# A change to a kernel

A Trainium2 kernel in Tile. Each change is traced through the code before it is run; then its result is given, and at the end why.

## The inputs

From the reference program:

~~~python
D_MODEL = 2048
BATCH = 1
SEQ = 256
DEPTH = 2
ALPHA = (2.0 * DEPTH) ** 0.25
BETA = (8.0 * DEPTH) ** -0.25
LN_EPS = 1e-5
HEAD_DIM = 64
N_HEADS = D_MODEL // HEAD_DIM
N_KV = N_HEADS // 8
GROUP = N_HEADS // N_KV
WINDOW = 128
BLOCK = 128
QKV_DIM = (N_HEADS + 2 * N_KV) * HEAD_DIM
POOL_WINDOWS = (2, 4, 8, 16)
N_POOL_GROUPS = len(POOL_WINDOWS)
POOL_GC = D_MODEL // N_POOL_GROUPS
N_KEYS = 128
N_EXPERTS = N_KEYS * N_KEYS
PEER_HEADS = 8
PEER_TOPK = 16
PEER_DK = 128
PEER_CHUNK = 128
N_ATTN_LAYERS = (DEPTH + 1) // 2
N_POOL_LAYERS = DEPTH // 2
kernel_name = "hybrid_swa_pool_peer_deepnorm"
_drawn_inputs = setup_inputs
def setup_inputs(seed: int = 0) -> dict:
    key = jax.random.key(seed)
    ks = jax.random.split(key, 14)
    f32 = jnp.float32
    x = jax.random.normal(ks[0], (BATCH, SEQ, D_MODEL), f32)
    w_qkv = jax.random.normal(ks[1], (N_ATTN_LAYERS, D_MODEL, QKV_DIM), f32) * D_MODEL ** -0.5
    col_scale = jnp.concatenate([jnp.ones(((N_HEADS + N_KV) * HEAD_DIM,), f32),
                                 jnp.full((N_KV * HEAD_DIM,), BETA, f32)])
    w_qkv = w_qkv * col_scale
    w_o = jax.random.normal(ks[2], (N_ATTN_LAYERS, N_HEADS * HEAD_DIM, D_MODEL), f32) * (
        (N_HEADS * HEAD_DIM) ** -0.5 * BETA)
    sinks = jax.random.normal(ks[3], (N_ATTN_LAYERS, N_HEADS), f32) * 0.5
    pool_w = jax.random.normal(ks[4], (N_POOL_LAYERS, N_POOL_GROUPS, POOL_GC, POOL_GC), f32) * (
        POOL_GC ** -0.5 * BETA)
    pool_scale = 1.0 + 0.02 * jax.random.normal(ks[5], (N_POOL_LAYERS, D_MODEL), f32)
    ln_gain = 1.0 + 0.02 * jax.random.normal(ks[6], (DEPTH, 2, D_MODEL), f32)
    ln_bias = 0.02 * jax.random.normal(ks[7], (DEPTH, 2, D_MODEL), f32)
    peer_w_query = jax.random.normal(ks[8], (DEPTH, D_MODEL, PEER_HEADS * 2 * PEER_DK), f32) * D_MODEL ** -0.5
    peer_sub_keys = jax.random.normal(ks[9], (DEPTH, PEER_HEADS, 2, N_KEYS, PEER_DK), f32) * PEER_DK ** -0.5
    peer_u = jax.random.normal(ks[10], (DEPTH, N_EXPERTS, D_MODEL), f32) * D_MODEL ** -0.5
    peer_v = jax.random.normal(ks[11], (DEPTH, N_EXPERTS, D_MODEL), f32) * (PEER_HEADS ** -0.5 * BETA)
    return {"x": x, "attn_w_qkv": w_qkv, "attn_w_o": w_o, "attn_sinks": sinks,
            "pool_w": pool_w, "pool_scale": pool_scale, "ln_gain": ln_gain, "ln_bias": ln_bias,
            "peer_w_query": peer_w_query, "peer_sub_keys": peer_sub_keys,
            "peer_u": peer_u, "peer_v": peer_v}
def setup_inputs(seed=0):
    import zlib
    import numpy as np
    out = dict(_drawn_inputs(seed))
    spreads = {}
    factors = {'attn_sinks': 6.853, 'pool_scale': 18.957}
    for name, (base, spread) in spreads.items():
        noise = np.random.default_rng([zlib.crc32(name.encode()), seed]).standard_normal(out[name].shape)
        drawn = base * np.exp(spread * noise) if base else spread * noise
        out[name] = __import__('jax').numpy.asarray(drawn.astype(out[name].dtype))
    for name, factor in factors.items():
        out[name] = (out[name] * factor).astype(out[name].dtype)
    return out
~~~

## The kernel

This version passes the check below. Parts that the changes do not touch are left out, as marked.

~~~python
import math
from contextlib import ExitStack
import numpy as np
import concourse.bass as bass
import concourse.tile as tile
from concourse import mybir
from concourse._compat import with_exitstack
F32 = mybir.dt.float32
BF = mybir.dt.bfloat16
F32R = mybir.dt.float32r
I32 = mybir.dt.int32
U32 = mybir.dt.uint32
AF = mybir.ActivationFunctionType
OP = mybir.AluOpType
AX = mybir.AxisListType
PSUM = bass.MemoryType.PSUM
D = 2048
T = 256
NCH = D // 128
# ... lines 20 to 22 left out
KEYS = 128
PH = 8
TOPK = 16
SLOTS = PH * TOPK
WINDOWS = (2, 4, 8, 16)
ALPHA = 4.0 ** 0.25
# ... lines 29 to 31 left out
GX = 512
GU = GX
GV = GX
NDU = (D - GU) // 128
NDV = D - GV
GBUFS = 7
# ... lines 38 to 49 stand in the diff
EXT_LEAD = 6
CATCH = 2
ACT_AT = 1
W_AT = 3
HOT_FROM = 4
HOT_PRE = 6
# ... lines 56 to 60 left out
def shape_constants():
# ... lines 62 to 70 left out
    src = np.arange(256)[:, None]
    t = np.arange(256)[None, :]
    for g, w in enumerate(WINDOWS):
        cnt = np.minimum(t + 1, w)
        m = np.where((src <= t) & (src > t - w), 1.0 / cnt, 0.0) - (src == t)
# ... lines 76 to 78 left out
def rows(ap, n, offset=0):
    return bass.AP(tensor=ap.tensor, offset=ap.offset + offset, ap=[[0, 128], [1, n]])
@with_exitstack
def trunk(ctx: ExitStack, tc: tile.TileContext, I, out):
    nc = tc.nc
    sync, act, dve, pool, pe = nc.sync, nc.scalar, nc.vector, nc.gpsimd, nc.tensor
    cst = ctx.enter_context(tc.tile_pool(name="cst", bufs=1))
    state = ctx.enter_context(tc.tile_pool(name="state", bufs=1))
    sm = ctx.enter_context(tc.tile_pool(name="sm", bufs=1))
    gp = ctx.enter_context(tc.tile_pool(name="gp", bufs=GBUFS))
    blk = ctx.enter_context(tc.tile_pool(name="blk", bufs=2))
    dd = ctx.enter_context(tc.tile_pool(name="dd", bufs=1))
    xrp = ctx.enter_context(tc.tile_pool(name="xrp", bufs=1))
    dram = ctx.enter_context(tc.tile_pool(name="dram", bufs=1, space=bass.MemoryType.DRAM))
    ps = ctx.enter_context(tc.tile_pool(name="ps", bufs=2, space=PSUM))
    ctx.enter_context(tc.manual_schedule())
    xg = [state.tile([128, GX], F32, name=f"xg{c}") for c in range(2)]
    xr = [None, None]
    x_dram = dram.tile([2, 128, D - GX], F32, name="x_dram")
    def xr_tiles():
        for c in range(2):
            xr[c] = xrp.tile([128, D - GX], F32, name=f"xr{c}", tag=f"xr{c}")
    def X(c, lo, hi):
        return xg[c][:, lo:hi] if hi <= GX else xr[c][:, lo - GX:hi - GX]
# ... lines 103 to 109 left out
    def ps_g(*shape):
        return ps.tile([128, *shape], F32, name="psg", tag="g", bufs=2)
    def ps_m(*shape):
        return ps.tile([128, *shape], F32, name="psm", tag="m", bufs=4)
    def ps_s(*shape):
        return ps.tile([128, *shape], F32, name="pss", tag="s", bufs=2)
    def d_tile(k, *shape, dt=F32):
        return dd.tile([128, *shape], dt, name=f"d{k}", tag=f"d{k}")
    def g_tile(*shape):
        return gp.tile([128, *shape], F32, name="gt", tag="g")
    ident = cst.tile([128, 128], F32, name="ident")
# ... lines 121 to 123 left out
    lnT = cst.tile([128, 2, 2, NCH], F32, name="lnT")
    identb = cst.tile([128, 128], BF, name="identb")
    def load_consts():
        C = I["consts"]
        act.dma_start(ident, C[:, C_ID:C_ID + 128])
        act.dma_start(iota, C[:, C_IO:C_IO + 128])
        act.dma_start(pidx, C[:, C_PI:C_PI + 1])
        act.dma_start(lnT.rearrange("p a b d -> p (a b d)"), I["ln_cols"])
        dve.tensor_copy(identb, ident)
        dve.tensor_scalar(npidx, pidx, -1.0, None, op0=OP.mult)
    def flat(t):
        return t.rearrange("p a b -> p (a b)")
    def ln_stats():
        return [sm.tile([128, 4, 6], F32, name=f"st{c}", tag=f"st{c}") for c in range(2)]
    def ln_scales(st):
        mv = sm.tile([128, 2, 2], F32, name="mv", tag="mv")
        for c in range(2):
            dve.bn_aggr(mv[:, c, :], st[c])
        v = sm.tile([128, 2], F32, name="v", tag="lnv")
        dve.tensor_scalar(v, mv[:, :, 1], EPS, None, op0=OP.add)
        r = sm.tile([128, 2], F32, name="r", tag="lnr")
        act.activation(r, v, AF.Sqrt)
        dve.reciprocal(r, r)
        q = sm.tile([128, 2], F32, name="q", tag="lnq")
        dve.tensor_tensor(q, r, r, op=OP.mult)
# ... lines 149 to 172 stand in the diff
        parts = []
# ... lines 174 to 179 stand in the diff
                    for c in range(2):
                        pe.transpose(pt[:, i, c * 128:(c + 1) * 128], X(c, (n + i) * 128, (n + i + 1) * 128), ident)
                for i in range(2):
                    if t is None:
                        u = gp.tile([128, 2, T], F32R, name="xq", tag="g")
                        hi, lo = u[:, 0], u[:, 1]
                    else:
                        hi, lo = t[:, 0, i], t[:, 1, i]
                    g, b = (lnT[:, l, k, n + i:n + i + 1] for k in range(2))
                    act.activation(hi, pt[:, i], AF.Identity, bias=b, scale=g)
                    dve.tensor_scalar(full[:, n + i], pt[:, i], g, b, op0=OP.mult, op1=OP.add)
                    dve.tensor_tensor(lo, full[:, n + i], hi.bitcast(F32), op=OP.subtract)
                    parts.append((hi, lo))
            return parts[d]
        def token_major(k):
            for c in range(2):
                xs = X(c, k * 512, (k + 1) * 512)
                for j, op in enumerate((OP.mult, OP.add)):
                    dve.tensor_tensor(xs, xs, rows_gb[:, j, k * 512:(k + 1) * 512], op=op)
        return chunk, token_major
    def gb_loader(l, s):
        tiles = {}
        def load(k):
            gb = [g_tile(512) for _ in range(2)]
            o = ((l * 2 + s) * D) + k * 512
            sync.dma_start(gb[0], rows(I["ln_gain"], 512, o))
            sync.dma_start(gb[1], rows(I["ln_bias"], 512, o))
            tiles[k] = gb
        def get(k):
            if k not in tiles:
                load(k)
            return tiles[k]
        get.load = load
        return get
    def residual(c, lo, hi, other):
        xs = X(c, lo, hi)
        dve.scalar_tensor_tensor(xs, xs, ALPHA, other, op0=OP.mult, op1=OP.add)
    def split(raw, hi, lo, eng):
        act.copy(hi, raw)
        eng.tensor_tensor(lo, raw, hi.bitcast(F32), op=OP.subtract)
        return hi, lo
    def part(pair, *sl):
        return pair[0][sl], pair[1][sl]
    def matmul3(o, a, b, start, stop):
        pe.matmul(o, a[0], b[0], start=start, stop=False, skip_group_check=True)
        pe.matmul(o, a[0], b[1], start=False, stop=False, skip_group_check=True)
        pe.matmul(o, a[1], b[0], start=False, stop=stop, skip_group_check=True)
    class Pieces:
        def __init__(self, n, fetch, ahead):
            self.n, self.fetch, self.ahead, self.raw, self.parts = n, fetch, ahead, [], []
        def load(self, upto):
            while len(self.raw) < min(upto, self.n):
                self.raw.append(self.fetch(len(self.raw)))
        def split(self, upto, eng):
            self.load(upto)
            while len(self.parts) < min(upto, self.n):
                k = len(self.parts)
                hi, lo = (blk.tile([128, SLOT], F32R, name=q, tag=q, bufs=3) for q in ("hi", "lo"))
                self.parts.append(split(self.raw[k], hi, lo, eng))
                self.load(k + self.ahead)
        def get(self, k, eng=dve):
            self.split(k + LEAD, eng)
            return self.parts[k]
    def weight_pieces(blocks):
        def fetch(k):
            slot = carve(8 * (k // 4 % NW), 4, 512)
            if k % 4 == 0:
                sync.dma_start(flat(slot), blocks[k // 4])
# ... lines 248 to 259 stand in the diff
            load_w(upto)
            while len(parts) < min(upto, len(order)):
# ... lines 262 to 288 stand in the diff
        vt = d_tile(1, 2, NKV * HD)
# ... lines 290 to 306 stand in the diff
        act.copy(vt, pv)
        for j in range(2):
            sync.dma_start(kT[64:128, 2 * j, :], kT[0:64, 2 * j, :])
            sync.dma_start(kT[0:64, 2 * j + 1, :], kT[64:128, 2 * j + 1, :])
        def attend(G, qT):
            S = [fr.tile([128, 8, 128 * (n + 1)], F32, name=f"s{n}", tag=f"s{n}") for n in range(2)]
            hold = {}
            def score(n, m0):
                nk = 128 * (n + 1)
                per = 512 // nk
                pq = [ps_s(per, nk) for _ in range(2)]
                for r in range(2):
                    for m in range(per):
                        pe.matmul(pq[r][:, m, :], qT[64 * r:64 * r + 64, m0 + m, n * 128:(n + 1) * 128],
                                  kT[64 * r:64 * r + 64, G, :nk], start=True, stop=True)
                for m in range(per):
                    for r in range(2):
# ... lines 324 to 346 stand in the diff
                return [(h0 + k // nb, k % nb) for k in range(4)]
            def turn(n, h0):
                pp = ps_s(512)
                for k, (h, b) in enumerate(blocks(n, h0)):
                    pe.transpose(pp[:, k * 128:(k + 1) * 128], S[n][:, h, b * 128:(b + 1) * 128], ident)
                pT = g_tile(4, 128)
                hold["n"] = hold.get("n", 0) + 1
                (act.copy if hold["n"] % 2 else dve.tensor_copy)(flat(pT), pp)
                hold[n, h0] = pT
            def value(n, h0):
                if h0 == 0:
                    hold["po", n] = ps_g(4, 128)
                po = hold["po", n]
                for k, (h, b) in enumerate(blocks(n, h0)):
                    m, r = divmod(h, 2)
                    pe.matmul(po[64 * r:64 * r + 64, m, :], vt[:, b, G * HD:(G + 1) * HD], hold[n, h0][:, k, :],
                              start=b == 0, stop=b == n)
                if h0 + 4 // (n + 1) == 8:
                    cols = (slice(None), slice(4 * G, 4 * G + 4), slice(n * 128, (n + 1) * 128))
                    hi = oT[0][cols]
# ... lines 367 to 376 stand in the diff
                for f, *args in todo.pop(0):
                    f(*args)
        todo = []
        for G in range(NKV):
            pq = [ps_m(2, T) for _ in range(2)]
            for d in range(NCH):
                w = next_w(8 + 8 * G + d // 2)
                xc = part(xs[d // 4], slice(None), d % 4)
                for m in range(4):
# ... lines 386 to 409 stand in the diff
        sync.dma_start(flat(wb), I["consts"][:, C_WB:C_END])
        ws.load(8)
        scs = carve(86, 4, 512)
        sync.dma_start(flat(scs), rows(I["pool_scale"], D))
        st = ln_stats()
        reach = 128 + max(WINDOWS)
        def mix(g):
            pair = []
            for h in range(2):
                pm = ps_s(2, T)
                for i in range(2):
                    d = 4 * g + 2 * h + i
                    pe.matmul(pm[:, i, :reach], X(0, d * 128, (d + 1) * 128), wb[:, g, :reach], start=i == 0,
                              stop=False, skip_group_check=True)
                    pe.matmul(pm[:, i, 128:], X(1, d * 128, (d + 1) * 128), wb[:, g, 256:], start=False,
                              stop=True, skip_group_check=True)
                t = d_tile(2 * (g % 2) + h, 2, 2, T, dt=F32R)
                split(pm, t[:, 0], t[:, 1], dve)
                pair.append(t)
            return pair
        nxt = mix(0)
        for g in range(4):
# ... lines 432 to 434 left out
            py = [ps_m(512) for c in range(2)]
# ... lines 436 to 446 left out
    def peer(l, chunk, token_major, ws, w0):
        ut, vt = I[f"ug{l}"], I[f"vg{l}"]
        def pair(name, dt=F32):
            return [sm.tile([128, SLOTS], dt, name=f"{name}{c}", tag=f"{name}{c}") for c in range(2)]
        gate, hg = pair("gate"), pair("hg")
        ij = [sm.tile([128, 2, SLOTS], F32, name=f"ij{c}", tag=f"ij{c}") for c in range(2)]
        bests = [h.rearrange("p (h k) -> p h k", h=PH) for h in pair("best")]
        jb, ei = pair("jb", BF), pair("ei", I32)
        iT, jT, hT = (sm.tile([128, T], F32, name=n, tag=n) for n in ("iT", "jT", "hT"))
        aT = hT
        def small(shape, name, dt=F32, bufs=2):
            return sm.tile([128, *shape], dt, name=name, tag=name, bufs=bufs)
# ... lines 459 to 468 left out
        issued = []
        used = [0]
        acc = [None]
        def issue(most=AHEAD):
            for _ in range(min(most, routed[0] - len(issued), used[0] + AHEAD - len(issued))):
                kind, c, s = queue[len(issued)]
                issued.append(gather(ut, GU, c, s) if kind == "u" else gather(vt, GV, c, s))
        def gathers(upto):
            while used[0] < min(upto, routed[0]):
                n = used[0]
                issue()
                kind, c, s = queue[n]
                t = issued[n]
                if kind == "u":
                    dve.scalar_tensor_tensor(t, t, 1.0, xg[c][:, :GU], op0=OP.mult, op1=OP.mult,
                                             accum_out=hg[c][:, s:s + 1])
                else:
                    if s == 0:
                        two = d_tile(c, 2, GV)
                        acc[0][c] = [two[:, 0], two[:, 1]]
                    a = acc[0][c][s % 2]
                    w = gate[c][:, s:s + 1]
                    if s == 0:
                        act.activation(a, xg[c][:, :GV], AF.Copy, scale=ALPHA)
                    if s == 1:
                        dve.tensor_scalar(a, t, w, None, op0=OP.mult)
                    else:
                        dve.scalar_tensor_tensor(a, t, w, a, op0=OP.mult, op1=OP.add)
                used[0] = n + 1
            issue()
        keys = carve(92, 16, KEYS)
        def top16(items):
            for b, k, src, scr in items:
                dve.max(b[:, 0:8], src)
            for b, k, src, scr in items:
# ... lines 504 to 509 stand in the diff
                dve.max_index(k[:, 8:16], b[:, 8:16], scr)
        def route_scores(G, q2):
            sc = [ps_s(4, KEYS) for c in range(2)]
            for c in range(2):
                for m in range(4):
                    pe.matmul(sc[c][:, m, :], q2[:, m, c * 128:(c + 1) * 128], keys[:, 4 * G + m, :], start=True,
                              stop=True)
# ... lines 517 to 524 stand in the diff
            sv = [r[c][0].rearrange("p (m k) -> p m k", m=4) for c in both]
            si = [r[c][1].bitcast(U32).rearrange("p (m k) -> p m k", m=4) for c in both]
            sif = [r[c][2].rearrange("p (w u k) -> p w u k", w=2, u=2) for c in both]
            pos = [r[c][3][:, :2 * TOPK].bitcast(U32).rearrange("p (u k) -> p u k", u=2) for c in both]
            ab = [r[c][4].bitcast(U32).rearrange("p (w u k) -> p w u k", w=2, u=2) for c in both]
            abf = [r[c][5].rearrange("p (m k) -> p m k", m=4) for c in both]
            s2 = [carve(112 + 2 * c, 4, KEYS) for c in both]
            cand = [carve(116 + 2 * c, 2 * TOPK, TOPK).rearrange("p (u a) b -> p u a b", u=2) for c in both]
# ... lines 533 to 548 stand in the diff
                dve.tensor_scalar(ab[c][:, 1], pos[c], 15, None, op0=OP.bitwise_and)
                dve.tensor_copy(abf[c], ab[c].rearrange("p w u k -> p (w u) k"))
                dve.tensor_tensor(oh[c], abf[c][:, :, :, None].to_broadcast(wide),
                                  iota[:, None, None, :TOPK].to_broadcast(wide), op=OP.is_equal)
# ... lines 553 to 568 stand in the diff
            dve.tensor_tensor(g, g, den[:, :, None].to_broadcast([128, PH, TOPK]), op=OP.mult)
        raws = []
        def raw_tiles():
            raws[:] = [xrp.tile([128, 3, SLOT], F32, name=f"raw{c}", tag=f"xr{c}") for c in range(2)]
        def table_pieces(tab, n, source):
            def fetch(k):
                t = raws[k % 2][:, k // 2 % 3, :]
                sync.dma_start(t, source(tab, k))
                return t
            return Pieces(n, fetch, RAWS)
# ... lines 579 to 593 stand in the diff
                xc = chunk(d)
                w = ws.get(w0 + NCH * G + d, pool)
                if G == 0 and d == 3:
                    sync.dma_start(flat(keys), I["keysT"][l])
                for m in range(4):
                    matmul3(pq[m // 2][:, m % 2, :], part(w, slice(None), slice(m * 128, (m + 1) * 128)), xc,
# ... lines 600 to 605 stand in the diff
                for c in range(2):
                    sync.dma_start(x_dram[c], xr[c])
                raw_tiles()
                u_pieces.load(RAWS)
# ... lines 610 to 625 stand in the diff
            dve.tensor_copy(jb[c], ij[c][:, 1, :])
        n0 = used[0]
# ... lines 628 to 640 stand in the diff
            pj = ps_s(4, 128)
            for u in range(4):
                pe.matmul(pj[:, u, :], identb[:, tt + u:tt + u + 1].to_broadcast([128, 128]), jb[c],
                          start=True, stop=True)
            oj = blk.tile([128, 4, 128], F32, name="oj", tag=("hi", "lo")[t0 // 4 % 2], bufs=3)
            act.activation(oj, pj, AF.Abs, bias=npidx)
            if unfinished:
                ext_r(unfinished.pop())
            unfinished.append(oj)
            return oj
        unfinished = []
        def ext_r(oj):
            act.activation(oj, oj, AF.Relu, bias=1.0, scale=-1.0)
        def ext_b(t0, oj):
            pm = ps_m(4, 128)
            for u in range(4):
                pe.matmul(pm[:, u, :], oj[:, u, :], HA[:, :, t0 + u], start=True, stop=True)
            for u in range(4):
                t = t0 + u
                jk = small((128,), "jk", BF, bufs=4)
                dve.scalar_tensor_tensor(jk, iota, iT[:, t:t + 1], pm[:, u, :], op0=OP.is_equal, op1=OP.mult,
                                         accum_out=hT[:, t:t + 1])
        def activate(c):
            pt = ps_s(128)
            pe.transpose(pt, hT[:, c * 128:(c + 1) * 128], ident)
            dve.tensor_tensor(hg[c], hg[c], pt, op=OP.add)
            act.activation(hg[c], hg[c], AF.Gelu)
        def weights(c):
            dve.tensor_tensor(gate[c], gate[c], hg[c], op=OP.mult)
            pt = ps_s(128)
# ... lines 671 to 709 left out
        n0 = used[0]
# ... lines 711 to 735 left out
        for _ in range(EXT_LEAD - 2):
            ext()
        def hots(upto):
            while len(o) < min(upto, n_grp):
                k = len(o)
                who = HOT_A if k < half else HOT_B
                o[k] = hot(k, "D" + who[k % len(who)])
# ... lines 743 to 756 left out
                place(4 * (k - 1), done)
            if k + WEIGH_AHEAD < n_grp:
                weigh(k + WEIGH_AHEAD, o[k + WEIGH_AHEAD][1])
            hots(k + 1 + HOT_AHEAD)
            catch_up(CATCH)
        place(T - 4, pa)
# ... lines 763 to 800 stand in the diff
        layer_norm(st, gb, after=store if l == 1 else None)
    with tc.tile_pool(name="fr", bufs=1) as fr:
        xr_tiles()
        st = attention(fr)
    HA = ctx.enter_context(tc.tile_pool(name="big", bufs=1)).tile([128, 128, T], F32, name="HA")
    arena[0] = HA.rearrange("p i t -> p (i t)")
    ws = weight_pieces([I["wq"][0, g, :, p * 2048:(p + 1) * 2048] for g in range(4) for p in range(4)])
    ws.load(8)
    peer(0, *mixer_norm(0, st), ws, 0)
    ws = weight_pieces([I["wpool"][g] for g in range(4)] +
                       [I["wq"][1, g, :, p * 2048:(p + 1) * 2048] for g in range(4) for p in range(4)])
    st = pooling(ws)
    peer(1, *mixer_norm(1, st), ws, 16)
def lay_out(inputs):
# ... lines 815 to 818 left out
    xs = a["x"][0]
    w = a["attn_w_qkv"][0]
    r = {
        "consts": shape_constants(),
        "x": xs,
        "xT": xs.T.reshape(NCH, 128, T).transpose(1, 0, 2).reshape(128, -1),
        "wqkv": pack(np.concatenate([w[:, D:], w[:, :D]], axis=1)),
        "wo": pack(a["attn_w_o"][0]),
# ... lines 827 to 843 left out
def kernel(**inputs):
# ... lines 845 to 848 left out
    I = {k: nc.dram_tensor(f"in_{k}", v.shape, mybir.dt.from_np(v.dtype), kind="ExternalInput").ap()
# ... lines 850 to 855 left out
~~~

## The check

Each version is built for the chip and then run in the instruction-level simulator with its race detector on. The run must end, and the outputs must be finite and agree with the reference within bounds. A version can fail by a data race, a semaphore race, a deadlock, NaN or inf, wrong values, a read of memory that it has not written, or a refusal by the build. The simulator fills memory that was never written with NaN and refuses most reads of bytes that still belong to an earlier tile. Tile gives a tile its slot at its first write; tiles of one tag take their slots in the order in which the code first writes them, while other ready work may be reordered; a deadlock over slots is found when the kernel is built. The race detector takes semaphore waits and drains, with what follows from them, as order. Queue order serves between TensorE's matmuls and transposes, except in the row-tile case below; on another engine it does not order a compute instruction's write after an earlier compute instruction's read, whatever the distance. It also counts as data races, when nothing orders them, two engines on one PSUM bank and 32-partition quadrant, reads included; two matmuls from different row tiles of one tiling mode into one bank and quadrant; and two Pool instructions in which different Q7 cores both read or both write the same 16 partitions, the cores being counted from each operand's start partition. A wait on an engine's compute instruction covers its earlier compute instructions. Most reads of SBUF or PSUM bytes last written under another tensor's name are refused, padding included.

## Change 1, to the kernel above

~~~diff
--- before.py
+++ after.py
@@ -38,12 +38,19 @@
 SLOT = 512
 NW = 8
 Q_RAWS = 24
-QGATHER = 0
-QMID = 0
 AHEAD = 6
 RAWS = 6
-PRE = 10
+PRE = 16
+PRE_SOLO = 3
+PRE_WAIT = 0
+PRE_A = "P"
+PRE_B = "PPD"
+ROUTE_AT = 1
 LEAD = 3
+V_TAIL = 3
+V_LAST = 120
+W_DVE = {0, 2, 4, 6}
+W_ALT = 52
 ULATE = 0
 HOT_AHEAD = 5
 EXT_AHEAD = 3
@@ -149,24 +156,24 @@
         dve.tensor_tensor(q, q, v, op=OP.mult)
         dve.tensor_scalar(q, q, -0.5, 1.5, op0=OP.mult, op1=OP.add)
         dve.tensor_tensor(r, r, q, op=OP.mult)
-        return mv[:, :, 0], r
+        mr = sm.tile([128, 1], F32, name="mr", tag="mr")
+        dve.tensor_scalar(mr, mv[:, 1, 0:1], r[:, 1:2], -1.0, op0=OP.mult, op1=OP.mult)
+        return mv[:, :, 0], r, mr
     def layer_norm(st, gb, after=None):
-        m, r = ln_scales(st)
+        m, r, mr = ln_scales(st)
         for k in range(4):
             g_t, b_t = gb(k)
-            for c in range(2):
-                xs = X(c, k * 512, (k + 1) * 512)
-                dve.scalar_tensor_tensor(xs, xs, m[:, c:c + 1], g_t, op0=OP.subtract, op1=OP.mult)
-                dve.scalar_tensor_tensor(xs, xs, r[:, c:c + 1], b_t, op0=OP.mult, op1=OP.add)
+            x0, x1 = (X(c, k * 512, (k + 1) * 512) for c in range(2))
+            act.activation(x1, x1, AF.Identity, bias=mr, scale=r[:, 1:2])
+            dve.scalar_tensor_tensor(x0, x0, m[:, 0:1], g_t, op0=OP.subtract, op1=OP.mult)
+            dve.tensor_tensor(x1, x1, g_t, op=OP.mult)
+            dve.scalar_tensor_tensor(x0, x0, r[:, 0:1], b_t, op0=OP.mult, op1=OP.add)
+            pool.tensor_tensor(x1, x1, b_t, op=OP.add)
             if after:
                 after(k)
     def mixer_norm(l, st):
-        m, r = ln_scales(st)
+        m, r, mr = ln_scales(st)
         rows_gb = carve(112, 2, D)
-        for k in range(4):
-            for c in range(2):
-                xs = X(c, k * 512, (k + 1) * 512)
-                dve.tensor_scalar(xs, xs, m[:, c:c + 1], r[:, c:c + 1], op0=OP.subtract, op1=OP.mult)
         sync.dma_start(rows_gb[:, 0], rows(I["ln_gain"], D, l * 2 * D))
         sync.dma_start(rows_gb[:, 1], rows(I["ln_bias"], D, l * 2 * D))
         full = carve(64, NCH, T)
@@ -174,6 +181,10 @@
         def chunk(d, ahead=2):
             while len(parts) <= min(d + ahead, NCH - 1):
                 n = len(parts)
+                if n % 4 == 0:
+                    x0, x1 = (X(c, n * 128, (n + 4) * 128) for c in range(2))
+                    dve.tensor_scalar(x0, x0, m[:, 0:1], r[:, 0:1], op0=OP.subtract, op1=OP.mult)
+                    act.activation(x1, x1, AF.Identity, bias=mr, scale=r[:, 1:2])
                 pt = ps_g(2, T)
                 t = None if n < GX // 128 else d_tile((n - GX // 128) // 2, 2, 2, T, dt=F32R)
                 for i in range(2):
@@ -248,12 +259,14 @@
             return slot[:, k % 4]
         return Pieces(4 * len(blocks), fetch, Q_RAWS)
     def attention(fr):
-        order = [("wqkv", g, p) for g in range(5) for p in range(8)] + [("wo", k, p) for k in range(4) for p in range(8)]
+        wo_order = [(k, p) for ps in (range(6), range(6, 8)) for k in range(2) for p in ps]
+        wo_order += [(k, p) for k in range(2, 4) for p in range(8)]
+        order = [("wqkv", g, p) for g in range(5) for p in range(8)] + [("wo", k, p) for k, p in wo_order]
         loaded, parts = [], []
         def load_w(upto):
             while len(loaded) < min(upto, len(order)):
                 name, g, p = order[len(loaded)]
-                raw = fr.tile([128, 2, 512], F32, name="wr", tag="wr", bufs=3)
+                raw = fr.tile([128, 2, 512], F32, name="wr", tag="wr", bufs=4)
                 sync.dma_start(flat(raw), I[name][g, :, p * 1024:(p + 1) * 1024])
                 loaded.append(raw)
         def split_w(upto):
@@ -262,27 +275,25 @@
                 k = len(parts)
                 hi = fr.tile([128, 2, 512], F32R, name="wh", tag="wh", bufs=4)
                 lo = fr.tile([128, 2, 512], F32R, name="wl", tag="wl", bufs=4)
-                parts.append(split(loaded[k], hi, lo, pool if k % 2 else dve))
-                load_w(len(parts) + 2)
+                parts.append(split(loaded[k], hi, lo, dve if k in W_DVE or k >= W_ALT and k % 2 else pool))
+                load_w(len(parts) + 3)
         def next_w(n):
             split_w(n + 3)
             return parts[n]
-        xs = []
-        for p in range(4):
-            raw = d_tile(p, 4, T)
-            sync.dma_start(flat(raw), I["xT"][:, p * 1024:(p + 1) * 1024])
-            load_w(p + 1)
-            xh, xl = (fr.tile([128, 4, T], F32R, name=f"x{k}{p}") for k in "hl")
-            xs.append(split(raw, xh, xl, dve))
-            split_w(p + 1)
+        xs = [tuple(fr.tile([128, 4, T], F32R, name=f"x{k}{p}") for k in "hl") for p in range(4)]
+        raw = [d_tile(p, 4, T) for p in range(4)]
+        halves = [(0, 0, 2), (0, 2, 4), (1, 0, 4), (2, 0, 4), (3, 0, 4)]
+        for n, (p, lo, hi) in enumerate(halves):
+            sync.dma_start(flat(raw[p][:, lo:hi]), I["xT"][:, (4 * p + lo) * T:(4 * p + hi) * T])
+            load_w((1, 2, 4, 4, 4)[n])
+        for n, (p, lo, hi) in enumerate(halves):
+            split(raw[p][:, lo:hi], xs[p][0][:, lo:hi], xs[p][1][:, lo:hi], dve)
+            split_w(min(n + 1, 4))
         load_consts()
         misc = d_tile(4, 256 + 2 * NH)
         nd, sink, sink8 = misc[:, :256], misc[:, 256:256 + NH], misc[:, 256 + NH:256 + 2 * NH]
         act.dma_start(nd, I["consts"][:, C_ND:C_ND + 256])
         act.dma_start(sink, rows(I["sinks"], NH))
-        for c in range(2):
-            act.dma_start(xg[c], I["x"][c * 128:(c + 1) * 128, :GX])
-            act.dma_start(xr[c], I["x"][c * 128:(c + 1) * 128, GX:])
         dve.tensor_scalar(sink8, sink, 8.0, None, op0=OP.mult)
         oT = tuple(fr.tile([128, NCH, T], F32R, name=f"o{k}") for k in "hl")
         kT = d_tile(0, NKV, T)
@@ -290,17 +301,16 @@
         pk = ps_m(2, T)
         pv = ps_m(2, T)
         for d in range(NCH):
-            if True:
-                p, i = divmod(d, 4)
-                s, e = d == 0, d == NCH - 1
-                w = next_w(d // 2)
-                xc = part(xs[p], slice(None), i)
-                for j in range(2):
-                    matmul3(pk[:, j, :], part(w, slice(None), d % 2, slice(j * 128, (j + 1) * 128)), xc,
-                            s and j == 0, e)
-                for c in range(2):
-                    matmul3(pv[:, c, :], part(xs[p], slice(None), i, slice(c * 128, (c + 1) * 128)),
-                            part(w, slice(None), d % 2, slice(256, 512)), s and c == 0, e)
+            p, i = divmod(d, 4)
+            s, e = d == 0, d == NCH - 1
+            w = next_w(d // 2)
+            xc = part(xs[p], slice(None), i)
+            for j in range(2):
+                matmul3(pk[:, j, :], part(w, slice(None), d % 2, slice(j * 128, (j + 1) * 128)), xc,
+                        s and j == 0, e)
+            for c in range(2):
+                matmul3(pv[:, c, :], part(xs[p], slice(None), i, slice(c * 128, (c + 1) * 128)),
+                        part(w, slice(None), d % 2, slice(256, 512)), s and c == 0, e)
         for j in range(2):
             act.copy(kT[0:64, 2 * j, :], pk[0:64, j, :])
             act.copy(kT[64:128, 2 * j + 1, :], pk[64:128, j, :])
@@ -324,23 +334,26 @@
                         h = 2 * (m0 + m) + r
                         dve.scalar_tensor_tensor(S[n][:, h, :], nd[:, 256 - nk:], 8.0 * SLOPES[8 * G + h],
                                                  pq[r][:, m, :], op0=OP.mult, op1=OP.add)
-            def soft(n):
-                s = S[n]
-                mx, nm, den, se = (sm.tile([128, 8], F32, name=k, tag=k, bufs=2) for k in ("mx", "nm", "den", "se"))
-                dve.tensor_reduce(mx, s, axis=AX.X, op=OP.max)
-                dve.tensor_tensor(mx, mx, sink8[:, 8 * G:8 * G + 8], op=OP.max)
-                dve.tensor_scalar(nm, mx, -0.125, None, op0=OP.mult)
-                dve.tensor_tensor(se, sink[:, 8 * G:8 * G + 8], nm, op=OP.add)
-                for h in range(8):
+            def soft(n, h0):
+                s, hs = S[n], slice(h0, h0 + 4)
+                if h0 == 0:
+                    hold[n] = [sm.tile([128, 8], F32, name=k, tag=k, bufs=2) for k in ("mx", "nm", "den", "se")]
+                mx, nm, den, se = hold[n]
+                hq = slice(8 * G + h0, 8 * G + h0 + 4)
+                dve.tensor_reduce(mx[:, hs], s[:, hs], axis=AX.X, op=OP.max)
+                dve.tensor_tensor(mx[:, hs], mx[:, hs], sink8[:, hq], op=OP.max)
+                dve.tensor_scalar(nm[:, hs], mx[:, hs], -0.125, None, op0=OP.mult)
+                dve.tensor_tensor(se[:, hs], sink[:, hq], nm[:, hs], op=OP.add)
+                for h in range(h0, h0 + 4):
                     act.activation(s[:, h, :], s[:, h, :], AF.Exp, bias=nm[:, h:h + 1], scale=0.125,
                                    accum_out=den[:, h:h + 1])
-                act.activation(se, se, AF.Exp)
-                hold["den", n] = den, se
-            def norm(n):
-                den, se = hold["den", n]
-                dve.tensor_tensor(den, den, se, op=OP.add)
-                dve.reciprocal(den, den)
-                for h in range(8):
+                act.activation(se[:, hs], se[:, hs], AF.Exp)
+            def norm(n, h0):
+                hs = slice(h0, h0 + 4)
+                _, _, den, se = hold[n]
+                dve.tensor_tensor(den[:, hs], den[:, hs], se[:, hs], op=OP.add)
+                dve.reciprocal(den[:, hs], den[:, hs])
+                for h in range(h0, h0 + 4):
                     dve.tensor_scalar(S[n][:, h, :], S[n][:, h, :], den[:, h:h + 1], None, op0=OP.mult)
             def blocks(n, h0):
                 nb = n + 1
@@ -367,10 +380,10 @@
                     act.copy(hi, po)
                     dve.tensor_tensor(oT[1][cols], po, hi.bitcast(F32), op=OP.subtract)
             return [
-                [(score, 0, 0)], [(soft, 0), (score, 1, 0)], [(score, 1, 2)], [(soft, 1)], [],
-                [(norm, 0)], [], [(turn, 0, 0)], [(turn, 0, 4), (norm, 1)], [(value, 0, 0)],
-                [(value, 0, 4), (turn, 1, 0)], [(turn, 1, 2)], [(value, 1, 0), (turn, 1, 4)],
-                [(value, 1, 2), (turn, 1, 6)], [(value, 1, 4)], [(value, 1, 6)],
+                [(score, 0, 0)], [(soft, 0, 0)], [(score, 1, 0)], [(soft, 0, 4)], [(score, 1, 2)],
+                [(soft, 1, 0), (norm, 0, 0)], [(norm, 0, 4)], [(turn, 0, 0), (soft, 1, 4)], [(turn, 0, 4)],
+                [(norm, 1, 0), (value, 0, 0)], [(value, 0, 4), (turn, 1, 0)], [(turn, 1, 2), (norm, 1, 4)],
+                [(value, 1, 0)], [(turn, 1, 4), (value, 1, 2)], [(turn, 1, 6), (value, 1, 4)], [(value, 1, 6)],
             ]
         def step(todo, n=1):
             for _ in range(min(n, len(todo))):
@@ -386,24 +399,30 @@
                     matmul3(pq[m // 2][:, m % 2, :], part(w, slice(None), d % 2, slice(m * 128, (m + 1) * 128)), xc,
                             d == 0 and m % 2 == 0, d == NCH - 1)
                 step(todo)
+            if G < 2:
+                act.dma_start(xg[G], I["x"][G * 128:(G + 1) * 128, :GX])
+                act.dma_start(xr[G], I["x"][G * 128:(G + 1) * 128, GX:])
             qT = d_tile(2 + G % 2, 4, T)
             for h in range(2):
                 act.copy(qT[:, 2 * h:2 * h + 2, :], pq[h])
             todo = attend(G, qT)
         st = ln_stats()
-        for k in range(4):
-            py = [ps_m(512) for _ in range(2)]
-            for d in range(NCH):
-                if k == 0 and d == 12:
-                    step(todo, 16)
-                w = next_w(40 + 8 * k + d // 2)
+        py = {}
+        for n, (k, p) in enumerate(wo_order):
+            if k not in py:
+                py[k] = [ps_m(512) for _ in range(2)]
+            if p == 6:
+                step(todo, len(todo))
+            w = next_w(40 + n)
+            for d in (2 * p, 2 * p + 1):
                 for c in range(2):
-                    matmul3(py[c], part(oT, slice(None), d, slice(c * 128, (c + 1) * 128)), part(w, slice(None), d % 2),
-                            d == 0, d == NCH - 1)
+                    matmul3(py[k][c], part(oT, slice(None), d, slice(c * 128, (c + 1) * 128)),
+                            part(w, slice(None), d % 2), d == 0, d == NCH - 1)
                 step(todo)
-            for c in range(2):
-                residual(c, k * 512, (k + 1) * 512, py[c])
-                dve.bn_stats(st[c][:, k, :], X(c, k * 512, (k + 1) * 512))
+            if p == 7:
+                for c in range(2):
+                    residual(c, k * 512, (k + 1) * 512, py[k][c])
+                    dve.bn_stats(st[c][:, k, :], X(c, k * 512, (k + 1) * 512))
         return st
     def pooling(ws):
         wb = carve(80, 4, 384)
@@ -504,6 +523,7 @@
                 dve.max_index(k[:, 0:8], b[:, 0:8], src)
             for b, k, src, scr in items:
                 dve.match_replace(scr, b[:, 0:8], src, NEG)
+            yield
             for b, k, src, scr in items:
                 dve.max(b[:, 8:16], scr)
             for b, k, src, scr in items:
@@ -517,8 +537,6 @@
             return sc
         def route(G, sc):
             both = range(2)
-            def more(n):
-                gathers(used[0] + n)
             hs = slice(2 * G * TOPK, (2 * G + 2) * TOPK)
             r = [[arena[0][:, 108 * 256 + (6 * c + k) * 64:108 * 256 + (6 * c + k + 1) * 64] for k in range(6)]
                  for c in both]
@@ -533,16 +551,17 @@
             c2 = [s2[c].rearrange("p (u a) b -> p u (a b)", u=2) for c in both]
             oh = [carve(120 + 4 * c, 4 * TOPK, TOPK).rearrange("p (m k) s -> p m k s", m=4) for c in both]
             for c in both:
-                top16([(sv[c][:, m, :], si[c][:, m, :], sc[c][:, m, :], s2[c][:, m, :]) for m in range(4)])
+                yield from top16([(sv[c][:, m, :], si[c][:, m, :], sc[c][:, m, :], s2[c][:, m, :]) for m in range(4)])
                 v = sv[c].rearrange("p (u w) k -> p u w k", w=2)
                 for u in range(2):
                     dve.tensor_tensor(cand[c][:, u], v[:, u, 0, :, None].to_broadcast([128, TOPK, TOPK]),
                                       v[:, u, 1, None, :].to_broadcast([128, TOPK, TOPK]), op=OP.add)
                 dve.tensor_copy(sif[c], si[c].rearrange("p (u w) k -> p w u k", w=2))
-                more(QMID)
+                yield
             for c in both:
                 best = bests[c][:, 2 * G:2 * G + 2, :]
-                top16([(best[:, u, :], pos[c][:, u, :], flat(cand[c][:, u]), c2[c][:, u, :]) for u in range(2)])
+                yield from top16([(best[:, u, :], pos[c][:, u, :], flat(cand[c][:, u]), c2[c][:, u, :]) for u in range(2)])
+                yield
             wide = [128, 4, TOPK, TOPK]
             for c in both:
                 dve.tensor_scalar(ab[c][:, 0], pos[c], 4, None, op0=OP.logical_shift_right)
@@ -553,16 +572,19 @@
                 dve.tensor_tensor(oh[c], oh[c],
                                   sif[c].rearrange("p w u s -> p (w u) s")[:, :, None, :].to_broadcast(wide),
                                   op=OP.mult)
-            more(QGATHER)
+                yield
             for c in both:
                 dve.tensor_reduce(ij[c][:, :, hs], oh[c].rearrange("p (w u) k s -> p w (u k) s", w=2), axis=AX.X,
                                   op=OP.add)
+                yield
                 dve.scalar_tensor_tensor(ei[c][:, hs], ij[c][:, 0, hs], float(KEYS), ij[c][:, 1, hs], op0=OP.mult,
                                          op1=OP.add)
-        def gates(c):
+        def gate_exp(c):
             g = gate[c].rearrange("p (h k) -> p h k", h=PH)
             dve.tensor_tensor(g, bests[c], bests[c][:, :, 0:1].to_broadcast([128, PH, TOPK]), op=OP.subtract)
             act.activation(g, g, AF.Exp)
+        def gate_norm(c):
+            g = gate[c].rearrange("p (h k) -> p h k", h=PH)
             den = small((PH,), "gden")
             dve.tensor_reduce(den, g, axis=AX.X, op=OP.add)
             dve.reciprocal(den, den)
@@ -579,15 +601,16 @@
         cut = NDU // 4
         u_pieces = table_pieces(I[f"ud{l}"], 128 * cut,
                                 lambda tab, k: tab[k // cut, :, k % cut * 512:(k % cut + 1) * 512])
-        def u_block(i, eng=dve):
+        def u_block(i, engs="D"):
             ph = ps_m(T)
             for j in range(cut):
-                w = u_pieces.get(cut * i + j, eng)
+                w = u_pieces.get(cut * i + j, pool if engs[j % len(engs)] == "P" else dve)
                 for d in range(4):
                     matmul3(ph, part(w, slice(None), slice(d * 128, (d + 1) * 128)), chunk(GX // 128 + 4 * j + d),
                             j + d == 0, 4 * j + d == NDU - 1)
             act.copy(HA[:, i, :], ph)
         prev = None
+        ws.split(w0 + LEAD, pool)
         for G in range(4):
             pq = [ps_m(2, T) for _ in range(2)]
             for d in range(NCH):
@@ -600,6 +623,9 @@
                             d == 0 and m % 2 == 0, d == NCH - 1)
                 if G == 0 and d >= 12:
                     token_major(d - 12)
+                if G > 0 and d == ROUTE_AT:
+                    for _ in route(G - 1, route_scores(G - 1, prev)):
+                        pass
                 if G == 3 and d > NCH - LEAD:
                     u_pieces.split(d - NCH + LEAD, pool)
             if G == 0:
@@ -610,16 +636,21 @@
             q2 = carve(100 + 4 * (G % 2), 4, T)
             for h in range(2):
                 act.copy(q2[:, 2 * h:2 * h + 2, :], pq[h])
-            if G > 0:
-                route(G - 1, route_scores(G - 1, prev))
             prev = q2
         sc = route_scores(3, prev)
         routed[0] = 64
+        rest = route(3, sc)
         for i in range(PRE):
-            u_block(i, pool)
-            if i >= 2:
-                issue(1)
-        route(3, sc)
+            u_block(i, PRE_A if i < PRE_SOLO else PRE_B)
+            if i >= PRE_SOLO:
+                if len(issued) < AHEAD:
+                    issue(1)
+                else:
+                    gathers(used[0] + 1)
+                if i >= PRE_SOLO + PRE_WAIT:
+                    next(rest, None)
+        for _ in rest:
+            pass
         routed[0] = n_u
         issue()
         for c in range(2):
@@ -628,13 +659,16 @@
         todo = n_u - n0 - ULATE
         for i in range(PRE, 128):
             u_block(i)
-            if i == PRE + 8:
-                for c in range(2):
-                    gates(c)
-                    for src, dst in ((ij[c][:, 0, :], iT), (ij[c][:, 1, :], jT)):
-                        pt = ps_g(128)
-                        pe.transpose(pt, src, ident)
-                        act.copy(dst[:, c * 128:(c + 1) * 128], pt)
+            if i in (PRE + 4, PRE + 5):
+                gate_exp(i - PRE - 4)
+            elif i in (PRE + 6, PRE + 7):
+                gate_norm(i - PRE - 6)
+            elif i in (PRE + 8, PRE + 9):
+                c = i - PRE - 8
+                for k, dst in enumerate((iT, jT)):
+                    pt = ps_g(128)
+                    pe.transpose(pt, ij[c][:, k, :], ident)
+                    act.copy(dst[:, c * 128:(c + 1) * 128], pt)
             gathers(n0 + todo * (i + 1 - PRE) // (128 - PRE))
         def ext_a(t0):
             c, tt = divmod(t0, 128)
@@ -763,38 +797,55 @@
         routed[0] = len(queue)
         issue()
         n_cut = NDV // 512
-        v_pieces = table_pieces(I[f"vd{l}"], 128 * n_cut,
-                                lambda tab, k: tab[k // n_cut * 128:(k // n_cut + 1) * 128,
-                                                   k % n_cut * 512:(k % n_cut + 1) * 512])
+        tail = 128 - V_TAIL
+        order = [(i, j) for i in range(tail) for j in range(n_cut)]
+        order += [(i, j) for j in range(n_cut) for i in range(tail, 128)]
+        def v_piece(tab, k):
+            i, j = order[k]
+            return tab[i * 128:(i + 1) * 128, j * 512:(j + 1) * 512]
+        v_pieces = table_pieces(I[f"vd{l}"], len(order), v_piece)
         pf = [[ps_m(512), ps_m(512), ps_s(512)] for c in range(2)]
         raw_tiles()
-        ahl = d_tile(5, 2, 2, T, dt=F32R)
+        ahl = [d_tile(5, 2, 2, T, dt=F32R)]
+        ahl += [d_tile(2 + k, 2, 2, T, dt=F32R) for k in range(V_TAIL // 2 - 1 + V_TAIL % 2)]
+        a_parts = {}
         def a_split(i):
-            return split(HA[:, i, :], ahl[:, i % 2, 0], ahl[:, i % 2, 1], dve)
+            if i < 128 and i not in a_parts:
+                t = ahl[max(0, i - tail) // 2]
+                a_parts[i] = split(HA[:, i, :], t[:, i % 2, 0], t[:, i % 2, 1], dve)
         n0 = used[0]
         todo = len(queue) - n0
-        a_cur = a_split(0)
-        for i in range(128):
-            a_nxt = a_split(i + 1) if i < 127 else None
-            for j in range(n_cut):
-                w = v_pieces.get(n_cut * i + j)
+        x_old, st = {}, ln_stats()
+        def total(j):
+            for c in range(2):
+                xs = X(c, GV + 512 * j, GV + 512 * j + 512)
+                dve.scalar_tensor_tensor(xs, x_old[c, j], ALPHA, pf[c][j], op0=OP.mult, op1=OP.add)
+                dve.bn_stats(st[c][:, 1 + j, :], xs)
+        a_split(0)
+        for k, (i, j) in enumerate(order):
+            w = v_pieces.get(k)
+            if j == 0:
+                a_split(i + 1)
+            for c in range(2):
+                matmul3(pf[c][j], part(a_parts[i], slice(None), slice(c * 128, (c + 1) * 128)), w, i == 0, i == 127)
+            if k < n_cut * V_LAST and j == n_cut - 1:
+                gathers(n0 + todo * (i + 1) // V_LAST)
+            if k == n_cut * V_LAST + 2:
                 for c in range(2):
-                    matmul3(pf[c][j], part(a_cur, slice(None), slice(c * 128, (c + 1) * 128)), w, i == 0, i == 127)
-            a_cur = a_nxt
-            gathers(n0 + todo * (i + 1) // 128)
-        xr_tiles()
-        for c in range(2):
-            sync.dma_start(xr[c], x_dram[c])
+                    dve.tensor_tensor(xg[c][:, :GV], acc[0][c][0], acc[0][c][1], op=OP.add)
+                    dve.bn_stats(st[c][:, 0, :], xg[c])
+                for q in range(n_cut):
+                    for c in range(2):
+                        x_old[c, q] = g_tile(512)
+                        sync.dma_start(x_old[c, q], x_dram[c][:, 512 * q:512 * q + 512])
+            if k == len(order) - LEAD:
+                xr_tiles()
+                for q in range(n_cut - 1):
+                    total(q)
         gb = gb_loader(l, 1)
         gb.load(0)
         gb.load(1)
-        st = ln_stats()
-        for c in range(2):
-            for j in range(n_cut):
-                residual(c, GV + 512 * j, GV + 512 * j + 512, pf[c][j])
-            dve.tensor_tensor(xg[c][:, :GV], acc[0][c][0], acc[0][c][1], op=OP.add)
-            for k in range(4):
-                dve.bn_stats(st[c][:, k, :], X(c, k * 512, (k + 1) * 512))
+        total(n_cut - 1)
         def store(k):
             for c in range(2):
                 act.dma_start(out[c * 128:(c + 1) * 128, k * 512:(k + 1) * 512], X(c, k * 512, (k + 1) * 512))
~~~

### Trace

1. Hunks in diff order.
 - Constants: `PRE` 10→16, split-engine patterns, `V_TAIL`, `V_LAST`, `W_DVE`.
 - `ln_scales`: new `mr` tile in `sm`. `layer_norm`: row half 1 goes through ScalarE, VectorE and Pool. `mixer_norm`/`chunk`: normalisation becomes lazy.
 - Attention: `wo_order`, `wr` bufs 3→4, `xT` halves, `xg`/`xr` loads moved, `soft`/`norm` split into head halves, new step list, `py` interleaved.
 - `top16`/`route` become generators; route call moved to `d == ROUTE_AT`.
 - `gates` split in two; `u_block` engine strings; PRE loop consumes gathers.
 - V phase: reordered tail, extra `ahl` tile on d2, `x_old` in tag g, `total`, early `xr_tiles()`.

2. `mr`: is it a legal operand, and is it right? `dve.tensor_scalar(mr, mv[:, 1, 0:1], r[:, 1:2], -1.0, ...)` gives -m·r for rows 128..255. Identity with `bias=mr, scale=r[:, 1:2]` gives x·r-m·r. The Trainium skill on ScalarE states `func(scale * in + bias)` with per-partition pointers. `mr` is written before either caller uses it.

3. `layer_norm`: x1 is scaled by ScalarE, multiplied by `g_t` on VectorE, then added on Pool with both inputs in SBUF. All start at partition 0, so core k keeps its own 16 partitions. `store` names the same X slice after the Pool add, and Tile orders it.

4. Lazy normalisation: could a transpose read raw columns? n runs 0,2,4..14; at n = 0,4,8,12 columns n*128..(n+4)*128 are normalised before `pt` is filled. n=0 gives hi=512, so `xg`; n=4 gives 512..1024, so `xr`. `token_major(0)` comes at G=0, d=12, where `chunk(12)` has already run n=12 and n=14. `raw_tiles()` comes after G=0. Closed.

5. Weight stream: `loaded` reaches 4, then `load_w(len(parts) + 3)`. After parts[0], the list reaches 4; after parts[1], raw 4 takes slot 0, already read by split 0. `next_w(n)` holds n..n+2 in 4 wh/wl slots. No slot waits on a later release.

6. Space of `fr`: wr 16, wh 16, wl 16, xs 32, oT 32, S 4+8, total 124 KiB. `HA` later takes 128 KiB beside the same outer pools, so the attention side is smaller.

7. The HA side is near the limit. Bytes: cst about 1600, xg 4096, g 7·2048=14336, blk 12288, dd 6·4096=24576, xrp 12288, HA 131072: 200256. Printed `sm` tiles are about 11424 with `mr` at 32 padded bytes. Total 211680 against about 208 KiB. Some small tiles are in omitted lines; only 32 bytes are new. The d2 use is 2·2·256·4=4096, no growth.

8. xT halves: columns (4p+lo)·256 to (4p+hi)·256; p=0 gives 0..512 and 512..1024, p=3 gives 3072..4096. Every part of `raw[p]` is written before its split. kT (d0), vt (d1), qT (d2, d3) are written after those splits.

9. Attention order: score(0,0) fills heads 0..7 of S[0] (per=4). score(1,0) at step 3 fills heads 0..3, score(1,2) at step 5 heads 4..7; soft(1,0) is step 6, soft(1,4) step 8. norm(0,0) step 6 precedes turn(0,0) step 8; norm(0,4) step 7 precedes turn(0,4) step 9. norm(1,0) step 10 precedes turn(1,0) step 11 and turn(1,2) step 12 (heads 0..3); norm(1,4) step 12 precedes turn(1,4) step 14. Each value follows its turn. The list has 16 entries, equal to NCH. Keys `hold[n]`, `hold["n"]`, `hold[n,h0]` differ.

10. Can two row tiles meet in one bank? `pq[0]` and `pq[1]` are separate ps_s banks, and a reuse waits on VectorE's read of the old tile, which itself waited for PE. Ordered.

11. `wo_order`: k=0 p0..5, k=1 p0..5, then p6,7 of each, then k=2, 3. py[0] and py[1] take four ps_m banks, each with its own `start` at d=0. Chunks d 0..11 belong to G 0..2, finished in the loops; the last G's 16 steps run over the first 24 d-steps, before p=6 needs d=12. py[2] waits for `residual` of k=0, issued earlier. `xg`/`xr` loads at G=0,1 precede the first residual.

12. Route at d=1: `q2` alternates KiB 100..103 and 104..107, and `prev` is overwritten two G later. `rows_gb` (112..127) is last read by token_major(3) at G=0, d=15, before route(0) writes there. keys arrive at G=0, d=3. `ws.split(w0 + LEAD, pool)` takes pieces in order within three slots; for w0=16 it reaches 19, and earlier pieces have earlier readers.

13. Could PRE=16 write over live route data? u_block 0..15 writes KiB 0..15; route uses 92..127. The old weight slots there are last read by splits before. sc holds both ps_s banks, but u_block uses ps_m only. The generator has 4+4+2+2=12 yields; 13 `next` calls plus the drain exhaust it.

14. Gathers during PRE: i=3..8 issue six, i=9..15 consume seven. `issue` caps outstanding at used+6, with 7 g slots. The chunk 0..3 xq tiles in tag g were last read at G=3. `routed` is still 64; the queue order is in omitted lines, but the earlier version also issued these entries before route(3).

15. Gates: gate_exp at i=20,21, norm at 22,23, transposes at 24,25, all after ei, ij and bests are complete. iT and jT are first read after the loop.

16. V tail: `order` has 125·3+9=384. a_split: 124→ahl[0][0], 125→ahl[0][1], 126→ahl[0][0] issued at k=375 after the matmuls of 124 (k=372..374), 127→ahl[1][1] at k=376. The three tail parts are last read at k=381, 382 and 383.

17. At k=362, `used` equals the queue length, since i=119 gives todo·120//120. So acc is final, and the six x_old tiles fit among seven g slots.

18. Does `xr_tiles()` at k=381 steal raw slots still needed? `get(381)` splits to 384, so all loads and splits are already issued. pf[c][0] stopped at k=377, pf[c][1] at 380, so total(0) and total(1) read finished sums while PE writes other banks. x_old is SBUF, pf the only PSUM input. total(2) follows k=383. All 1536 xr columns are written before layer_norm.

19. Slot deadlock in g? Tiles are x_old ×6, then gb ×4. The seventh slot takes gb 0; the next three take x_old slots freed by total(0) and total(1), issued before `gb.load`. At total(2) six tiles live. No cycle.

20. No fault is found. The riskiest new access is total's write into a fresh xr tile over raw slots; the full split by `get(381)` closes it. Remaining doubt is the tight SBUF total and the unseen queue order. The forecast is a pass.

Verdict before the run: it passes the check (chance of passing: 88 in 100).

### Result

The version passed the check.

## Why change 1 passed

A near version deadlocked:

~~~text
DeadlockException: Deadlock detected!
Tile xr1_20262 (needed by I-20265, InstTensorScalarPtr from kernel.py::822) is waiting for a slot of tag 'xr1' (without tag= or offset=, a tile's tag is its name) of pool 'xrp' (bufs=1); all of that tag's slots are held by raw1_14522.
Tile gt_20297 (needed by I-20299, InstDMACopy from kernel.py::216) is waiting for a slot of tag 'g' of pool 'gp' (bufs=7); all of that tag's slots are held by gt_20045, gt_20047, gt_20049, gt_20051, gt_20053, gt_20293, gt_20294.
If the tiles on a line above must be live at the same time, raise bufs= for their tag or give some of them another tag.
  line 903, in kernel: with tile.TileContext(nc) as tc:
~~~

From that version to this one:

~~~diff
--- before.py
+++ after.py
@@ -839,5 +839,5 @@
                         x_old[c, q] = g_tile(512)
                         sync.dma_start(x_old[c, q], x_dram[c][:, 512 * q:512 * q + 512])
-            if k == len(order) - LEAD - 1:
+            if k == len(order) - LEAD:
                 xr_tiles()
                 for q in range(n_cut - 1):
~~~

The easiest place to break is the early `xr_tiles()`. `xr{c}` and `raw{c}` share tag `xr{c}` in `xrp` with bufs=1, so the first write in `total` needs every reader of the raw tile already issued. `order` has 384 entries and LEAD is 3. At `k == len(order) - LEAD`, k is 381: `get(381)` has split pieces up to 383, and nothing reads `raws` afterwards.

The near version fires at k=380. `get(380)` stops at piece 382. Piece 383 is odd, so it sits in `raws[1]`, and its split comes later in the code, at `get(381)`. The message shows the xr1 write waiting on raw1_14522. It does not name the pending reader; by the printed code the only one not yet issued is the split of 383, whose VectorE subtract stands behind the blocked `total`. Piece 382 was split, so tag `xr0` was free and one `x_old` slot was released. That leaves five old `gt` tiles plus gt_20293 and gt_20294, likely `gb.load(0)`'s pair, so the second message line looks like a consequence.

The one-slot rule comes from the code and the message; the build found the cycle, so no program existed. pf[c][0] and pf[c][1] end at k=377 and k=380, so sums were not the trouble.

On a chip. No chip run of this version is shown, and a pass in the simulator leaves that open.

The trace in hindsight. Step 18 decided it: it asks whether `xr_tiles()` takes raw slots still needed and closes that with `get(381)` splitting to 384, the very margin the near version loses by one. Step 20 names the same access. Step 14 errs in one clause: before route(3) the earlier version had issued at most six entries, since `issue` caps at `used[0] + AHEAD` and nothing had been consumed, while this one has issued thirteen by the end of the PRE loop. Recounted and agreeing: 384 entries, 12 yields against 13 `next` calls, 124 KiB for `fr`, 211680 bytes against about 208 KiB, six `x_old` among seven slots. Step 19 counts the four `gb` tiles loaded before total(2), not the later loads inside `layer_norm`. Steps 7 and 14 rested partly on left-out lines; the pass settles, for this checker, that space suffices and that the queue order holds.

To carry over. When a tile that shares a one-slot tag is first written earlier in a software-pipelined loop, compute from the lookahead which loop trip issues the last read of the old tile, and check that the new write comes after it in code order.
